# Layer 2 mLSTM decay matrix: running-max rows broadcast by DMA and GpSimd, causal cut applied to the exponentials, replacing the matmul broadcast with an additive mask

A Trainium2 kernel in Tile, reviewed for correctness before it was run.

## The reference

~~~python
import jax
import jax.numpy as jnp
from jax import lax
import numpy as np
D_MODEL = 1024
BATCH = 1
SEQ = 256
DEPTH = 2
N_MIXERS = 2
EPS = 1e-6
A_HEADS = 16
A_GROUPS = 4
A_HEAD_DIM = 64
A_WIDTH = A_HEADS * A_HEAD_DIM
CMP_LEN = 32
CMP_STRIDE = 16
CMP_HIDDEN = 256
SLC_LEN = 64
SLC_TOP = 16
WIN = 512
Q_BLOCK = 64
A_KV_COLS = 6 * A_GROUPS * A_HEAD_DIM
A_SPLITS = (A_WIDTH, A_WIDTH + A_KV_COLS, A_WIDTH + A_KV_COLS + 3 * A_HEADS)
A_IN_COLS = 2 * A_WIDTH + A_KV_COLS + 3 * A_HEADS
B_HEADS = 8
B_QK_DIM = 128
B_V_DIM = 256
B_WIDTH = B_HEADS * B_V_DIM
B_QK_COLS = 2 * B_HEADS * B_QK_DIM
CONV_WIDTH = 4
CHUNK = 64
B_SPLITS = (B_QK_COLS, B_QK_COLS + B_WIDTH, B_QK_COLS + B_WIDTH + B_HEADS,
            B_QK_COLS + B_WIDTH + 2 * B_HEADS, B_QK_COLS + 2 * B_WIDTH + 2 * B_HEADS)
B_IN_COLS = B_QK_COLS + 3 * B_WIDTH + 2 * B_HEADS
kernel_name = 'nsa_mlstm_hybrid_block'
def rmsnorm(x, g):
    xf = x.astype(jnp.float32)
    xf = xf * lax.rsqrt(jnp.mean(xf * xf, axis=-1, keepdims=True) + EPS)
    return xf.astype(x.dtype) * g
def alibi_slopes(n):
    return jnp.asarray(2.0 ** (-8.0 * np.arange(1, n + 1) / n), jnp.float32)
def masked_probs(s, mask):
    s = jnp.where(mask, s, -jnp.inf)
    m = jnp.max(s, axis=-1, keepdims=True)
    m = jnp.where(jnp.isfinite(m), m, 0.0)
    p = jnp.exp(s - m)
    return p / jnp.maximum(jnp.sum(p, axis=-1, keepdims=True), 1e-30)
def selection_overlap(seq):
    n_cmp = seq // CMP_STRIDE - CMP_LEN // CMP_STRIDE + 1
    n_sel = seq // SLC_LEN
    c0 = np.arange(n_cmp)[:, None] * CMP_STRIDE
    s0 = np.arange(n_sel)[None, :] * SLC_LEN
    ov = np.clip(np.minimum(c0 + CMP_LEN, s0 + SLC_LEN) - np.maximum(c0, s0), 0, None)
    return jnp.asarray(ov / CMP_LEN, jnp.float32)
def compress_tokens(kv, pe, w1, b1, w2, b2):
    B, S, G, DH = kv.shape
    r = CMP_LEN // CMP_STRIDE
    n_chunk = S // CMP_STRIDE
    n_cmp = n_chunk - r + 1
    chunks = kv.reshape(B, n_chunk, CMP_STRIDE, G, DH)
    blocks = jnp.concatenate([chunks[:, i:i + n_cmp] for i in range(r)], axis=2) + pe[:, None, :]
    flat = blocks.transpose(0, 1, 3, 2, 4).reshape(B, n_cmp, G, CMP_LEN * DH)
    return jax.nn.gelu(flat @ w1 + b1) @ w2 + b2
def nsa_mixer(h, w_in, cmp_pe, cmp_w1, cmp_b1, cmp_w2, cmp_b2, w_out):
    B, S, _ = h.shape
    G, HG, DH = A_GROUPS, A_HEADS // A_GROUPS, A_HEAD_DIM
    f32 = jnp.float32
    scale = DH ** -0.5
    slopes = alibi_slopes(A_HEADS).reshape(G, HG)
    q, kv, gate_logits, z = jnp.split(h @ w_in, A_SPLITS, axis=-1)
    q = q.reshape(B, S, G, HG, DH)
    kv = kv.reshape(B, S, 6, G, DH)
    t = jnp.arange(S)
    k_cmp = compress_tokens(kv[:, :, 0], cmp_pe[0], cmp_w1[0], cmp_b1[0], cmp_w2[0], cmp_b2[0])
    v_cmp = compress_tokens(kv[:, :, 1], cmp_pe[1], cmp_w1[1], cmp_b1[1], cmp_w2[1], cmp_b2[1])
    n_cmp = k_cmp.shape[1]
    end_c = jnp.arange(n_cmp) * CMP_STRIDE + (CMP_LEN - 1)
    dist_c = (t[:, None] - end_c[None, :]).astype(f32)
    s_cmp = jnp.einsum('bsghd,bcgd->bghsc', q, k_cmp).astype(f32) * scale - slopes[:, :, None, None] * dist_c
    p_cmp = masked_probs(s_cmp, dist_c >= 0)
    o_cmp = jnp.einsum('bghsc,bcgd->bsghd', p_cmp.astype(v_cmp.dtype), v_cmp)
    n_sel = S // SLC_LEN
    n_top = min(SLC_TOP, n_sel)
    imp = jnp.einsum('bghsc,cj->bgsj', p_cmp, selection_overlap(S))
    blk = jnp.arange(n_sel)[None, :]
    cur = (t // SLC_LEN)[:, None]
    forced = (blk == 0) | (blk == cur) | (blk == cur - 1)
    score = jnp.where(forced, jnp.inf, jnp.where(blk <= cur, imp, -jnp.inf))
    _, sel_idx = lax.top_k(score, n_top)
    k_slc = kv[:, :, 2].reshape(B, n_sel, SLC_LEN, G, DH).transpose(0, 3, 1, 2, 4)
    v_slc = kv[:, :, 3].reshape(B, n_sel, SLC_LEN, G, DH).transpose(0, 3, 1, 2, 4)
    gather = jax.vmap(jax.vmap(lambda blocks, ix: blocks[ix]))
    pad = ((0, 0), (WIN, 0), (0, 0), (0, 0))
    k_win = jnp.pad(kv[:, :, 4], pad)
    v_win = jnp.pad(kv[:, :, 5], pad)
    n_qb = S // Q_BLOCK
    q_blocks = jnp.moveaxis(q.reshape(B, n_qb, Q_BLOCK, G, HG, DH), 1, 0)
    idx_blocks = jnp.moveaxis(sel_idx.reshape(B, G, n_qb, Q_BLOCK, n_top), 2, 0)
    def query_block(args):
        j, qb, ib = args
        q0 = j * Q_BLOCK
        tq = q0 + jnp.arange(Q_BLOCK)
        ks = gather(k_slc, ib)
        vs = gather(v_slc, ib)
        key_pos = ib[..., None] * SLC_LEN + jnp.arange(SLC_LEN)
        dist = (tq[None, None, :, None, None] - key_pos).astype(f32)[:, :, None]
        s = jnp.einsum('bqghd,bgqnkd->bghqnk', qb, ks).astype(f32) * scale - slopes[None, :, :, None, None, None] * dist
        p = masked_probs(s.reshape(B, G, HG, Q_BLOCK, -1), (dist >= 0).reshape(B, G, 1, Q_BLOCK, -1))
        o_s = jnp.einsum('bghqm,bgqmd->bqghd', p.astype(vs.dtype), vs.reshape(B, G, Q_BLOCK, -1, DH))
        kw = lax.dynamic_slice_in_dim(k_win, q0, WIN + Q_BLOCK, axis=1)
        vw = lax.dynamic_slice_in_dim(v_win, q0, WIN + Q_BLOCK, axis=1)
        kpos = q0 - WIN + jnp.arange(WIN + Q_BLOCK)
        dist_w = tq[:, None] - kpos[None, :]
        mask_w = (dist_w >= 0) & (dist_w < WIN) & (kpos[None, :] >= 0)
        s = jnp.einsum('bqghd,bkgd->bghqk', qb, kw).astype(f32) * scale - slopes[None, :, :, None, None] * dist_w.astype(f32)
        p = masked_probs(s, mask_w)
        o_w = jnp.einsum('bghqk,bkgd->bqghd', p.astype(vw.dtype), vw)
        return o_s, o_w
    o_slc, o_win = lax.map(query_block, (jnp.arange(n_qb), q_blocks, idx_blocks))
    o_slc = jnp.moveaxis(o_slc, 0, 1).reshape(B, S, G, HG, DH)
    o_win = jnp.moveaxis(o_win, 0, 1).reshape(B, S, G, HG, DH)
    gates = jax.nn.sigmoid(gate_logits).reshape(B, S, 3, G, HG, 1)
    o = gates[:, :, 0] * o_cmp + gates[:, :, 1] * o_slc + gates[:, :, 2] * o_win
    y = o.reshape(B, S, A_WIDTH) * jax.nn.silu(z)
    return y @ w_out
def causal_conv(x, w, b):
    C = x.shape[-1]
    y = lax.conv_general_dilated(x, w[:, None, :], window_strides=(1,), padding=[(CONV_WIDTH - 1, 0)],
                                 dimension_numbers=('NWC', 'WIO', 'NWC'), feature_group_count=C)
    return y + b
def mlstm_chunkwise(q, k, v, i_pre, log_f):
    B, H, S, DK = q.shape
    DV = v.shape[-1]
    N, L = S // CHUNK, CHUNK
    f32 = jnp.float32
    q = q.reshape(B, H, N, L, DK)
    k = k.reshape(B, H, N, L, DK)
    v = v.reshape(B, H, N, L, DV)
    i_pre = i_pre.reshape(B, H, N, L)
    b = jnp.cumsum(log_f.reshape(B, H, N, L), axis=-1)
    g = b[..., -1]
    a = g[..., None] - b + i_pre
    m_loc = jnp.max(a, axis=-1)
    w = jnp.exp(a - m_loc[..., None])
    c_loc = jnp.einsum('bhnlk,bhnlv->bhnkv', k * w[..., None], v)
    n_loc = jnp.einsum('bhnl,bhnlk->bhnk', w, k)
    def step(carry, xs):
        c_st, n_st, m_st = carry
        c_l, n_l, m_l, g_l = xs
        m_new = jnp.maximum(g_l + m_st, m_l)
        s_old = jnp.exp(g_l + m_st - m_new)
        s_new = jnp.exp(m_l - m_new)
        c_next = s_old[..., None, None] * c_st + s_new[..., None, None] * c_l
        n_next = s_old[..., None] * n_st + s_new[..., None] * n_l
        return (c_next, n_next, m_new), (c_st, n_st, m_st)
    init = (jnp.zeros((B, H, DK, DV), f32), jnp.zeros((B, H, DK), f32), jnp.zeros((B, H), f32))
    xs = (jnp.moveaxis(c_loc, 2, 0), jnp.moveaxis(n_loc, 2, 0), jnp.moveaxis(m_loc, 2, 0), jnp.moveaxis(g, 2, 0))
    _, (c_prev, n_prev, m_prev) = lax.scan(step, init, xs)
    c_prev = jnp.moveaxis(c_prev, 0, 2)
    n_prev = jnp.moveaxis(n_prev, 0, 2)
    m_prev = jnp.moveaxis(m_prev, 0, 2)
    causal = jnp.tril(jnp.ones((L, L), bool))
    log_d = jnp.where(causal, b[..., :, None] - b[..., None, :] + i_pre[..., None, :], -jnp.inf)
    m_inter = b + m_prev[..., None]
    m_j = jnp.maximum(jnp.max(log_d, axis=-1), m_inter)
    s = jnp.einsum('bhnjk,bhnsk->bhnjs', q, k) * jnp.exp(log_d - m_j[..., None])
    w_inter = jnp.exp(m_inter - m_j)
    num = jnp.einsum('bhnjs,bhnsv->bhnjv', s, v) + w_inter[..., None] * jnp.einsum('bhnjk,bhnkv->bhnjv', q, c_prev)
    den = jnp.sum(s, axis=-1) + w_inter * jnp.einsum('bhnjk,bhnk->bhnj', q, n_prev)
    h = num / jnp.maximum(jnp.abs(den), jnp.exp(-m_j))[..., None]
    return h.reshape(B, H, S, DV)
def mlstm_mixer(h, w_in, conv_w, conv_b, gate_b, head_g, w_out):
    B, S, _ = h.shape
    H, DK, DV = B_HEADS, B_QK_DIM, B_V_DIM
    f32 = jnp.float32
    qk, v, gi, gf, og, z = jnp.split(h @ w_in, B_SPLITS, axis=-1)
    qk = jax.nn.silu(causal_conv(qk, conv_w, conv_b))
    q, k = jnp.split(qk, 2, axis=-1)
    q = q.reshape(B, S, H, DK).transpose(0, 2, 1, 3).astype(f32)
    k = k.reshape(B, S, H, DK).transpose(0, 2, 1, 3).astype(f32) * (DK ** -0.5)
    v = v.reshape(B, S, H, DV).transpose(0, 2, 1, 3).astype(f32)
    i_pre = (gi + gate_b[0]).astype(f32).transpose(0, 2, 1)
    log_f = jax.nn.log_sigmoid((gf + gate_b[1]).astype(f32)).transpose(0, 2, 1)
    hh = mlstm_chunkwise(q, k, v, i_pre, log_f)
    hh = hh * lax.rsqrt(jnp.mean(hh * hh, axis=-1, keepdims=True) + EPS)
    hh = hh.transpose(0, 2, 1, 3).reshape(B, S, B_WIDTH).astype(h.dtype) * head_g
    y = jax.nn.sigmoid(og) * hh * jax.nn.silu(z)
    return y @ w_out
def setup_inputs(seed: int = 0) -> dict:
    key = jax.random.key(seed)
    ks = jax.random.split(key, 20)
    D = D_MODEL
    n_a = (DEPTH + 1) // 2
    n_b = DEPTH // 2
    def nrm(k, shape, s):
        return jax.random.normal(k, shape, jnp.float32) * s
    x = nrm(ks[0], (BATCH, SEQ, D), 1.0)
    c = nrm(ks[1], (BATCH, D), 1.0)
    ada_w = nrm(ks[2], (DEPTH, D, 3 * D), 0.3 * D ** -0.5)
    ada_b = nrm(ks[3], (DEPTH, 3 * D), 0.01)
    norm_g = 1.0 + nrm(ks[4], (DEPTH, D), 0.02)
    final_g = 1.0 + nrm(ks[5], (D,), 0.02)
    a_w_in = nrm(ks[6], (n_a, D, A_IN_COLS), D ** -0.5)
    a_cmp_pe = nrm(ks[7], (n_a, 2, CMP_LEN, A_HEAD_DIM), 0.1)
    a_cmp_w1 = nrm(ks[8], (n_a, 2, CMP_LEN * A_HEAD_DIM, CMP_HIDDEN), (CMP_LEN * A_HEAD_DIM) ** -0.5)
    a_cmp_b1 = nrm(ks[9], (n_a, 2, CMP_HIDDEN), 0.01)
    a_cmp_w2 = nrm(ks[10], (n_a, 2, CMP_HIDDEN, A_HEAD_DIM), CMP_HIDDEN ** -0.5)
    a_cmp_b2 = nrm(ks[11], (n_a, 2, A_HEAD_DIM), 0.01)
    a_w_out = nrm(ks[12], (n_a, A_WIDTH, D), A_WIDTH ** -0.5)
    b_w_in = nrm(ks[13], (n_b, D, B_IN_COLS), D ** -0.5)
    b_conv_w = nrm(ks[14], (n_b, CONV_WIDTH, B_QK_COLS), CONV_WIDTH ** -0.5)
    b_conv_b = nrm(ks[15], (n_b, B_QK_COLS), 0.01)
    b_i_bias = nrm(ks[16], (n_b, B_HEADS), 0.1)
    b_f_bias = jnp.linspace(3.0, 6.0, B_HEADS, dtype=jnp.float32)[None, :] + nrm(ks[17], (n_b, B_HEADS), 0.1)
    b_gate_b = jnp.stack([b_i_bias, b_f_bias], axis=1)
    b_head_g = 1.0 + nrm(ks[18], (n_b, B_WIDTH), 0.02)
    b_w_out = nrm(ks[19], (n_b, B_WIDTH, D), B_WIDTH ** -0.5)
    return {'x': x, 'c': c, 'ada_w': ada_w, 'ada_b': ada_b, 'norm_g': norm_g, 'final_g': final_g,
            'a_w_in': a_w_in, 'a_cmp_pe': a_cmp_pe, 'a_cmp_w1': a_cmp_w1, 'a_cmp_b1': a_cmp_b1,
            'a_cmp_w2': a_cmp_w2, 'a_cmp_b2': a_cmp_b2, 'a_w_out': a_w_out,
            'b_w_in': b_w_in, 'b_conv_w': b_conv_w, 'b_conv_b': b_conv_b, 'b_gate_b': b_gate_b,
            'b_head_g': b_head_g, 'b_w_out': b_w_out}
def reference(x, c, ada_w, ada_b, norm_g, final_g,
              a_w_in, a_cmp_pe, a_cmp_w1, a_cmp_b1, a_cmp_w2, a_cmp_b2, a_w_out,
              b_w_in, b_conv_w, b_conv_b, b_gate_b, b_head_g, b_w_out):
    for i in range(DEPTH):
        shift, scale, gate = jnp.split(c @ ada_w[i] + ada_b[i], 3, axis=-1)
        h = rmsnorm(x, norm_g[i]) * (1.0 + scale[:, None, :]) + shift[:, None, :]
        li = i // N_MIXERS
        if i % N_MIXERS == 0:
            y = nsa_mixer(h, a_w_in[li], a_cmp_pe[li], a_cmp_w1[li], a_cmp_b1[li],
                          a_cmp_w2[li], a_cmp_b2[li], a_w_out[li])
        else:
            y = mlstm_mixer(h, b_w_in[li], b_conv_w[li], b_conv_b[li], b_gate_b[li],
                            b_head_g[li], b_w_out[li])
        x = x + gate[:, None, :] * y
    return rmsnorm(x, final_g)
_drawn_inputs = setup_inputs
def setup_inputs(seed=0):
    import zlib
    import numpy as np
    out = dict(_drawn_inputs(seed))
    spreads = {}
    factors = {'ada_b': 8.0,
     'norm_g': 8.0,
     'final_g': 7.202,
     'a_cmp_pe': 7.765,
     'a_cmp_b1': 21.575,
     'a_cmp_b2': 42.338,
     'b_conv_b': 200.0,
     'b_head_g': 136.634}
    for name, (base, spread) in spreads.items():
        noise = np.random.default_rng([zlib.crc32(name.encode()), seed]).standard_normal(out[name].shape)
        drawn = base * np.exp(spread * noise) if base else spread * noise
        out[name] = jnp.asarray(drawn.astype(out[name].dtype))
    for name, factor in factors.items():
        out[name] = (out[name] * factor).astype(out[name].dtype)
    return out
~~~

## The kernel before

This version passed the check below.

Parts that the change does not touch are left out, as marked.

~~~python
import numpy as np
import concourse.bacc as bacc
import concourse.bass as bass
import concourse.tile as tile
from concourse import mybir
from concourse.bass_utils import run_bass_kernel_spmd
F32 = mybir.dt.float32
F32R = mybir.dt.float32r
BF16 = mybir.dt.bfloat16
I32 = mybir.dt.int32
AF = mybir.ActivationFunctionType
OP = mybir.AluOpType
AX = mybir.AxisListType
P = 128
SEQ = 256
D = 1024
KC = D // P
SLOPES = [float(np.float32(2.0 ** (-8.0 * h / 16))) for h in range(1, 17)]
BIG = 1e32
class Kernel:
    def __init__(self, nc, tc, t):
        self.nc, self.tc, self.t = nc, tc, t
        self.names = 0
    def nm(self, base):
        self.names += 1
        return f"{base}_{self.names}"
    def bank(self, i):
        return self.pp.tile([P, 512], F32, name=self.nm("bank"), tag=f"b{i}", bufs=1)
    def T(self, pool, shape, dt=F32, tag=None, bufs=1):
        tag = tag or self.nm("one")
        return pool.tile(shape, dt, name=self.nm(tag), tag=tag, bufs=bufs)
    RAW = 10
    SMALL = 12
    WBUF = 6
# ... lines 35 to 54 left out
    def _load_one(self):
# ... lines 56 to 62 left out
        else:
            raw = self.pw.tile([P, 1024], F32, name=self.nm("raw"), tag="raw", bufs=self.RAW)
# ... lines 65 to 75 left out
    def take_raw(self, count):
# ... lines 77 to 87 left out
        return out
    def take(self, hold=False):
        while self.queue[self.pos][0] is None:
            self.pos += 1
# ... lines 92 to 119 left out
    def part_tiles(self, m):
        if m in self.spare:
            return self.spare[m]
        return [self.pw.tile([P, 1024], F32R, name=self.nm(tag), tag=tag, bufs=self.WBUF) for tag in ("wh", "wl")]
# ... lines 124 to 169 left out
    def rms_rsqrt(self, ss, n, bias=None):
        nc, pc = self.nc, self.pc
        bias = self.eps if bias is None else bias
        S = lambda tag: self.T(pc, [P, 2], tag=tag, bufs=2)[:, :n]
        s, v, y, a = S("rq_s"), S("rq_v"), S("rq_y"), S("rq_a")
        nc.scalar.activation(s, ss, AF.Sqrt, scale=1.0 / D, bias=bias)
        nc.vector.tensor_scalar(v, ss, 1.0 / D, bias, op0=OP.mult, op1=OP.add)
        nc.vector.reciprocal(y, s)
        nc.vector.tensor_tensor(a, y, y, op=OP.mult)
# ... lines 179 to 193 left out
    def build(self):
        nc, tc = self.nc, self.tc
        with (
            tc.tile_pool(name="pc", bufs=1) as self.pc,
            tc.tile_pool(name="pw", bufs=1) as self.pw,
            tc.tile_pool(name="pp", bufs=1, space=bass.MemoryType.PSUM) as self.pp,
        ):
            with tc.tile_pool(name="p1", bufs=1) as self.p1:
                self.setup()
                self.layer1()
            with tc.tile_pool(name="p2", bufs=1) as self.p2:
                self.layer2()
    def warm(self, n, i=7):
        b = self.bank(i)
        for _ in range(n):
            self.nc.tensor.matmul(b, self.still[:, 0:P], self.still, start=True, stop=True)
    def setup(self):
        nc, t, pc = self.nc, self.t, self.pc
# ... lines 212 to 222 left out
        g = nc.gpsimd
        still = self.still = self.T(self.p1, [P, 512], BF16, tag="y32", bufs=2)
        nc.vector.memset(still, 0.0)
        self.warm(9)
        self.eps = self.T(pc, [P, 1])
        g.memset(self.eps, 1e-6)
        pra = self.T(self.p1, [57, P])
        prb = self.T(self.p1, [96, P])
        self.ident = self.T(pc, [P, P])
        g.memset(self.ident, 0.0)
        g.affine_select(self.ident, self.ident, pattern=[[-1, P]], compare_op=OP.not_equal, fill=1.0, base=0, channel_multiplier=1)
        self.sel = self.T(pc, [P, P])
        g.memset(self.sel, 0.0)
        for j in range(4):
            g.memset(self.sel[32 * j : 32 * j + 1], 1.0)
        self.b1bc = self.T(self.p1, [P, 256])
        self.b2v = self.T(self.p1, [P, 64])
        self.w2k = self.T(self.p1, [P, 2, 2, 64])
        self.w2v = self.T(self.p1, [P, 2, 64])
        self.bif = self.T(pc, [8, 2])
        for j in range(2):
            g.dma_start(self.bif[:, j : j + 1], t["b_gate_b"][0, j].rearrange("(h o) -> h o", o=1))
        self.int1 = self.T(pc, [P, 8], I32)
        self.intm = self.T(pc, [P, 8], I32)
        g.memset(self.int1, 1)
        g.memset(self.intm, 0x7FFFFFFF)
        self.dm = self.T(self.p1, [P, 4, SEQ])
        for j in range(4):
            g.iota(self.dm[:, j], pattern=[[-1, SEQ]], base=P, channel_multiplier=1, allow_small_or_imprecise_dtypes=True)
            if j:
                g.tensor_scalar(self.dm[:, j], self.dm[:, j], 4.0 ** -j, None, op0=OP.mult)
            g.affine_select(self.dm[:, j], self.dm[:, j], pattern=[[-1, SEQ]], compare_op=OP.is_ge, fill=BIG, base=P, channel_multiplier=1)
        self.dc = self.T(self.p1, [P, 2, 4, 4, 16])
        for a in range(2):
            g.iota(self.dc[:, a].rearrange("p i g s -> p (i g) s"), pattern=[[0, 16], [-16, 16]], base=P * a - 31, channel_multiplier=1, allow_small_or_imprecise_dtypes=True)
            for i in range(4):
                for gg in range(4):
                    g.tensor_scalar(self.dc[:, a, i, gg], self.dc[:, a, i, gg], SLOPES[gg * 4 + i], None, op0=OP.mult)
            g.affine_select(self.dc[:, a].rearrange("p i g s -> p (i g) s"), self.dc[:, a].rearrange("p i g s -> p (i g) s"), pattern=[[0, 16], [-16, 16]], compare_op=OP.is_ge, fill=BIG, base=P * a - 31, channel_multiplier=1)
        m32 = self.T(self.p1, [P, P])
        g.memset(m32, 0.0)
        g.affine_select(m32, m32, pattern=[[1, P]], compare_op=OP.is_ge, fill=-1e30, base=0, channel_multiplier=-1)
        self.mask = self.T(pc, [P, P], BF16)
        self.identb = self.T(pc, [P, P], BF16)
        self.selh = self.T(pc, [P, 8], F32R)
        g.tensor_copy(self.mask, m32)
        g.tensor_copy(self.identb, self.ident)
        nc.vector.tensor_copy(self.selh, self.ident[:, 32:40])
        nc.vector.tensor_copy(self.selh[0:8], self.ident[0:8, 0:8])
        self.slc = self.T(self.p1, [P, 4])
        for i in range(4):
            g.memset(self.slc[:, i : i + 1], SLOPES[i])
        self.prc, self.pra, self.prb = prc, pra, prb
    def small_loads(self):
        nc, t = self.nc, self.t
        row = lambda ap: ap.rearrange("(a p) -> a p", p=P)
        self.small = []
        self.small.append((self.pra[0:32], t["a_cmp_pe"][0].rearrange("j (u r) d -> (j u) (r d)", r=2)))
        self.small.append((self.pra[32:40], row(t["norm_g"][1])))
        self.small.append((self.pra[40:56], row(t["ada_b"][1, 0:2048])))
        for j in range(2):
            self.small.append((self.pra[56:57, 64 * j : 64 * j + 64], t["a_cmp_b2"][0, 0:1]))
        self.small.append((self.prb[0:64], t["b_conv_w"][0].rearrange("j (c p) -> (j c) p", p=P)))
        self.small.append((self.prb[64:80], row(t["b_conv_b"][0])))
        self.small.append((self.prb[80:96], row(t["b_head_g"][0])))
        for j in range(2):
            self.small.append((self.b1bc[64 * j : 64 * j + 64], t["a_cmp_b1"][0, j].partition_broadcast(64)))
        self.small.append((self.b2v, t["a_cmp_b2"][0, 1].partition_broadcast(P)))
        for j in range(2):
            self.small.append((self.w2k[:, :, j], t["a_cmp_w2"][0, 0].rearrange("(a p) d -> p a d", p=P)))
        self.small.append((self.w2v, t["a_cmp_w2"][0, 1].rearrange("(a p) d -> p a d", p=P)))
    def layer1(self):
        nc, t, pc, p1 = self.nc, self.t, self.pc, self.p1
        ident = self.ident
        self.stream_init()
        win = t["a_w_in"][0]
        def rows_stream(kk):
            for kind in "qs" if kk < KC - 1 else "sq":
                c0, c1 = (0, 1024) if kind == "q" else (1024, 1792)
                self.add(kind, [P, c1 - c0], (lambda v: v, win[kk * P : kk * P + P, c0:c1]))
            return [len(self.queue) - 2, len(self.queue) - 1]
        place = []
        for kk in range(KC):
            self.cols_stream(0, kk, P)
            if kk:
                tag, bufs = {3: ("KH", 1), 4: ("KL", 1), 7: ("KH", 1)}.get(kk, ("Q", 4))
                for n in range(2):
                    self.homes[len(self.queue) - 2 + n] = tag, n if bufs == 1 else 0, bufs
# ... lines 311 to 333 left out
    def first_phase(self, place):
        nc, pc, p1, ident = self.nc, self.pc, self.p1, self.ident
        self.explicit = True
        bt = self.bank(6)
        nc.tensor.transpose(bt[:, 0:32], self.prc, ident[:32, :32])
        self.warm(6)
        pca = self.pca = self.T(pc, [P, 96])
        nc.vector.tensor_copy(pca[:, 0:32], bt[:, 0:32])
        self.crep = self.T(pc, [P, KC, 32])
        nc.vector.tensor_copy(self.crep, pca[:, 0:8].unsqueeze(2).to_broadcast([P, 8, 32]))
        nc.vector.tensor_scalar(pca[:, 24:32], pca[:, 24:32], 1.0, None, op0=OP.add)
        xT = self.T(p1, [P, KC, SEQ], tag="xT")
# ... lines 346 to 351 left out
        for cs in (slice(0, P), slice(P, D)):
            nc.vector.tensor_scalar(xn[1][:, cs], self.x[:, 1, cs], r[:, 1:2], None, op0=OP.mult)
            nc.scalar.activation(xn[0][:, cs], self.x[:, 0, cs], AF.Copy, scale=r[:, 0:1])
        def rows(kk):
            bank = self.bank(7)
            self.ada_rows(bank, self.take_raw(2), SEQ)
            A = self.T(pc, [P, 512], tag="adaA", bufs=2)
            nc.vector.tensor_copy(A[:, :SEQ], bank[:, :SEQ])
            return A
        def modulate(kk, A, lo=None):
            cols = self.ada_sums(A, 8, 16, 24, kk, 7, "cols", 1)
            nc.scalar.activation(self.hh[:, kk], xT[:, kk], AF.Identity, bias=cols[:, 0:1], scale=cols[:, 1:2])
            h32 = self.T(p1, [P, SEQ], tag="y32", bufs=2)
            if lo:
# ... lines 366 to 370 left out
        def transposed(kc, n, b):
            b = b.rearrange("p (k m) -> p k m", k=n)
            for k in range(n):
                for a in range(2):
                    nc.tensor.transpose(b[:, k, a * P : a * P + P], xn[a][:, (kc + k) * P : (kc + k) * P + P], ident)
            return xT[:, kc : kc + n], b
        def parameters():
            bt = self.bank(7)
            nc.tensor.transpose(bt[:, 0:57], self.pra, ident[:57, :57])
            nc.tensor.transpose(bt[:, 64:160], self.prb, ident[:96, :96])
            nc.vector.tensor_copy(pca[:, 32:89], bt[:, 0:57])
            nc.vector.tensor_scalar(pca[:, 80:88], pca[:, 80:88], 1.0, None, op0=OP.add)
# ... lines 383 to 385 left out
        def proj(kk):
            for n, c0 in ((8, 0), (6, 4)) if kk < KC - 1 else ((6, 4), (8, 0)):
                wh, wl = self.take()
                for m in range(3):
                    for ch in range(n):
                        out = acc[c0 + ch // 2][:, (ch % 2) * 256 : (ch % 2) * 256 + 256]
                        w, h = ((wh, self.hh), (wl, self.hh), (wh, self.hl))[m]
                        nc.tensor.matmul(out, w[:, ch * P : ch * P + P], h[:, kk], start=(kk == 0 and m == 0 and ch % 2 == 0), stop=(kk == 7 and m == 2), skip_group_check=True)
                        yield
        bank, raws = self.bank(7), self.take_raw(2)
# ... lines 396 to 400 left out
        A = self.T(pc, [P, 512], tag="adaA", bufs=2)
# ... lines 402 to 407 left out
        copies.append(transposed(5, 1, b6[:, SEQ:]))
        self.guests_in = True
        for n in range(2):
            nc.scalar.activation(*copies[n], AF.Copy)
# ... lines 412 to 416 left out
        for kk in range(KC):
            for n, _ in enumerate(proj(kk)):
                if (kk, n) == (6, 34):
                    parameters()
                if kk < KC - 1:
                    if n == (9 if kk else 17):
                        A = rows(kk + 1)
# ... lines 424 to 435 left out
    def evac_cmp(self, accs):
        nc, p1 = self.nc, self.p1
        self.E, self.F = [], {}
        for n, acc in enumerate(accs):
            E = self.T(p1, [P, 4, 17, 8], tag="tz", bufs=2)
# ... lines 441 to 448 left out
    def embed(self, n, o):
        F = self.F[n, o] = self.T(self.p1, [P, 8, 4, 16], tag="PT", bufs=4)
        pe = self.pca[:, 32 + 16 * n + 8 * o : 40 + 16 * n + 8 * o]
        self.nc.vector.tensor_tensor(F.rearrange("p u g s -> p g s u"), self.E[n][:, :, o : 16 + o], pe.unsqueeze(1).unsqueeze(1).to_broadcast([P, 4, 16, 8]), op=OP.add)
    def dup_split(self, K, br, acc):
        nc = self.nc
        KH, KL = K
# ... lines 456 to 461 left out
        for K in (KH, KL):
            for half in range(2):
                nc.gpsimd.dma_start(sl(K, 1 - half, half), sl(K, half, half))
    def gemm_tok(self, out, wh, wl, kk, a, first, last):
        nc = self.nc
        sl = slice(a * P, a * P + P)
# ... lines 468 to 470 left out
    def nsa(self, acc):
        nc, t, p1, pc, ident = self.nc, self.t, self.p1, self.pc, self.ident
        KH = self.KH = self.T(p1, [P, 4, 512], F32R, tag="KH")
        KL = self.KL = self.T(p1, [P, 4, 512], F32R, tag="KL")
        V = self.V = [self.T(p1, [P, 2, SEQ]) for _ in range(2)]
        G = self.G = self.T(p1, [P, 2, 48])
        self.gate0, self.cols1 = self.T(pc, [P, D], tag="gate"), []
        Q = self.Q = []
# ... lines 479 to 800 left out
    def gate_steps(self, n, bi):
# ... lines 802 to 806 left out
        A = self.T(self.pc, [P, 512], tag="adaA", bufs=2)
# ... lines 808 to 815 left out
    def cols_steps(self, s, bi):
# ... lines 817 to 821 left out
        A = self.T(self.pc, [P, 512], tag="adaA", bufs=2)
# ... lines 823 to 826 left out
    def S(self, n):
        nc, p1 = self.nc, self.p1
        i, gp = n // 2, n % 2
        Q, KH, KL = self.Q[i], self.KH, self.KL
# ... lines 831 to 965 left out
    def gate_stream(self, l, n):
        for j in range(4):
            src = self.t["ada_w"][l, 256 * j : 256 * j + 256, 2048 + 512 * n : 2560 + 512 * n].rearrange("(k p) m -> p k m", p=P)
            self.add(None, [P, 2, 512], (lambda v: v, src))
    def gate_sums(self, n, bias, ones, out, bi):
        nc = self.nc
        acc, src = self.T(self.pc, [P, 512], tag="adaA", bufs=2), bias[:, 512 * n : 512 * n + 512]
# ... lines 973 to 983 left out
    def gate_rows(self, l, n, out, bi):
# ... lines 985 to 990 left out
        A = self.T(self.pc, [P, 512], tag="adaA", bufs=2)
# ... lines 992 to 995 left out
        nc.vector.tensor_copy(out[:, 512 * n : 512 * n + 512], bank)
    def out_proj(self, pieces, N, parts, rows, pin=False):
        nc = self.nc
        def mm(k, wh, wl, a, c0, c1, out, pin=False):
            yh, yl = rows(k)
            sl = slice(a * P, a * P + P)
# ... lines 1002 to 1034 left out
    def boundary(self):
        self.turn()
        self.explicit = False
    def turn(self):
        nc, pc, p1, pieces = self.nc, self.pc, self.p1, self.pieces
# ... lines 1040 to 1051 left out
        held = {}
        def last(a, half, ks):
            for k in ks:
                self.out_mm(k, *held[k], a, *pieces[a][half])
        def square(a, half):
# ... lines 1057 to 1059 left out
            nc.scalar.activation(xn[a, half], self.x[:, a, halves[half]], AF.Square, accum_out=ss[a][:, half : half + 1])
        def scale(a):
            r = self.rms_rsqrt(ss[a][:, 1:2], 1, ss[a][:, 2:3])
            nc.scalar.activation(xn[a, 0], self.x[:, a, halves[0]], AF.Copy, scale=r)
            nc.vector.tensor_scalar(xn[a, 1], self.x[:, a, halves[1]], r, None, op0=OP.mult)
        h32 = {}
        def transposed(a):
            for k4 in range(2):
                b = self.bank(4 - 4 * a + k4)
                h32[a, k4] = b, self.T(p1, [P, 544], tag="tz", bufs=2)[:, :512].rearrange("p (k m) -> p k m", k=4)
                for k in range(4):
                    nc.tensor.transpose(b[:, k * P : k * P + P], xn[a, k4][:, k * P : k * P + P], self.ident)
        def modulate(a):
            for k4 in range(2):
                b, h = h32[a, k4]
                for k in range(4):
# ... lines 1076 to 1080 left out
                    else:
                        nc.scalar.activation(h[:, k], b[:, k * P : k * P + P], AF.Identity, bias=sh, scale=sc)
        def rounded(a):
            for k4 in range(2):
# ... lines 1085 to 1092 left out
        def products(out, blocks, a, n, ms=range(3)):
            per = 1024 // n
            for m in ms:
                for k0, (wh, wl) in blocks:
                    for k in range(min(per, KC - k0)):
                        l, w = ((self.hh, wh), (self.hl, wh), (self.hh, wl))[m if n == 512 else (0, 2, 1)[m]]
                        nc.tensor.matmul(out, l[:, k0 + k, a * P : a * P + P], w[:, k * n : k * n + n], start=(k0 + k == 0 and m == 0),
                                         stop=(k0 + k == KC - 1 and m == 2), skip_group_check=True)
        held[2] = self.take()
        for n in range(4):
            self.T_pair(7, n // 2, n % 2)
            if n < 2:
                self.split_next()
            last(n % 2, n // 2, [2])
        for k in range(3, 8):
            held[k] = self.take(hold=True)
        self.PV(7)
        self.gated(3)
# ... lines 1111 to 1113 left out
        for a in range(2):
            for half in range(2):
                last(a, half, [3])
        for half in range(2):
            last(0, half, [4, 5])
        for half in range(2):
            last(0, half, [6, 7])
        hi(3)
        square(0, 0)
# ... lines 1123 to 1125 left out
        A = self.T(pc, [P, 512], tag="adaA", bufs=2)
        nc.scalar.activation(A, bank, AF.Copy)
        for half in range(2):
            last(1, half, [4, 5])
        scale(0)
        lo(3)
        self.cols1.append(self.ada_sums(A, 64, 72, 80, 3, 6, "cols1", 2))
        transposed(0)
        for half in range(2):
            last(1, half, [6, 7])
        modulate(0)
        hi(4)
# ... lines 1138 to 1144 left out
        products(bs[0][:, 0:272], first, 0, 272, (0, 1))
        scale(1)
        lo(4)
        w = [(2 * n, self.take(hold=True)) for n in range(2)]
        hi(5)
        vs = [self.bank(4 + a) for a in range(2)]
# ... lines 1151 to 1159 left out
        lo(5)
        w.append((4, self.take(hold=True)))
        products(vs[0], w[2:], 0, 512, (0, 1))
        products(bs[1][:, 0:272], first, 1, 272)
        GT = self.T(pc, [P, 2, 16])
        for a in range(2):
            nc.vector.tensor_copy(GT[:, a], bs[a][:, 256:272])
        def todo():
            products(vs[0], w[2:], 0, 512, (2,))
            w.append((6, self.take(hold=True)))
            products(vs[0], w[3:], 0, 512)
            products(vs[1], w, 1, 512)
        self.begun = (bs, GT), (vs, todo)
    def tok_unit(self, outs, chunkwise=False):
        n = int(outs[0].shape[1])
        per = 1024 // n
        held = []
        for k0 in range(0, KC, per):
            w = self.take(hold=bool(held))
            todo = [(a, w, k0 + k, k) for a in range(2) for k in range(min(per, KC - k0))]
            if chunkwise:
                held += [x for x in todo if x[0]]
                todo = [x for x in todo if not x[0]]
            if k0 + per >= KC:
                todo += held
            for a, (hi, lo), kk, k in todo:
                sl = slice(k * n, k * n + n)
                self.gemm_tok(outs[a], hi[:, sl], lo[:, sl], kk, a, first=(kk == 0), last=(kk == KC - 1))
    def ws_unit(self, b):
        for k in range(2):
            wh, wl = self.take()
            for ch in range(2):
                for k4 in range(4):
                    sl = slice(k4 * 256 + ch * P, k4 * 256 + ch * P + P)
                    self.gemm_ws(b[:, ch * 256 : ch * 256 + 256], wh[:, sl], wl[:, sl], 4 * k + k4, first=(k == 0 and k4 == 0 and ch == 0), last=(k == 1 and k4 == 3))
    def next_bank(self):
        self.units = getattr(self, "units", -1) + 1
        return self.bank((6, 7, 4, 5, 0, 1)[self.units % 6])
    def layer2(self):
        nc, t, pc, p2, ident = self.nc, self.t, self.pc, self.p2, self.ident
        pcb = self.pcb
        g = nc.gpsimd
        V = self.T(p2, [P, 2, 8, 258], F32R, tag="V")
        VL = [self.T(p2, [P, 2, 258], F32R, tag=f"num{h}") for h in range(8)]
        NUM = {}
        den = self.T(p2, [P, 2, 8])
        g.memset(V.bitcast(F32)[:, :, :, 256:258], 1.0)
        for h in range(8):
            g.memset(VL[h].bitcast(F32)[:, :, 256:258], 0.0)
        def values(a, hs, src):
            nc.scalar.activation(V[:, a, hs, 0:256], src, AF.Copy)
            for j, h in enumerate(range(8)[hs]) if isinstance(hs, slice) else ((None, hs),):
                s = src if j is None else src[:, j]
                nc.vector.tensor_sub(VL[h][:, a, 0:256], s, V[:, a, h, 0:256].bitcast(F32))
        mask, identb, selh = self.mask, self.identb, self.selh
        def v_unit(h, n):
            if n == 1:
                b = self.next_bank()
                self.tok_unit([b[:, a * 256 : a * 256 + 256] for a in range(2)], chunkwise=True)
                values(slice(0, 2), h, b.rearrange("p (a d) -> p a d", a=2))
                return
            bs = [self.next_bank() for _ in range(2)]
            self.tok_unit(bs)
            for a in range(2):
                values(a, slice(h, h + 2), bs[a].rearrange("p (h d) -> p h d", h=2))
        (bs, GT), (vs, todo) = self.begun
        for a in range(2):
            values(a, 7, bs[a][:, 0:256])
        todo()
        for a in range(2):
            values(a, slice(0, 2), vs[a].rearrange("p (h d) -> p h d", h=2))
        rows = self.T(p2, [8, 9, SEQ], tag="QK")
        gi, xf, e, u, sp, d, ones, Fc, M = [rows[:, n] for n in range(9)]
        nM = self.T(p2, [P, 384], F32R)
        GF = self.T(p2, [P, 2, 2, 8])
        g.memset(ones, 1.0)
        g.memset(nM.bitcast(F32), 0.0)
        bg, bt = self.bank(2), self.bank(3)
        with self.tc.high_priority():
            for a in range(2):
                for n in range(2):
                    c = n * SEQ + a * P
                    nc.tensor.transpose(bg[0:8, c : c + P], GT[:, a, 8 * n : 8 * n + 8], ident)
            nc.vector.tensor_scalar(xf, bg[0:8, SEQ:], self.bif[:, 1:2], None, op0=OP.add)
            nc.vector.tensor_scalar(gi, bg[0:8, 0:SEQ], self.bif[:, 0:1], None, op0=OP.add)
            nc.scalar.activation(e, xf, AF.Abs)
            nc.scalar.activation(e, e, AF.Exp, scale=-1.0)
            nc.vector.tensor_scalar(u, e, 1.0, None, op0=OP.add)
            nc.scalar.activation(sp, u, AF.Ln)
            nc.vector.scalar_tensor_tensor(d, u, -1.0, e, op0=OP.add, op1=OP.subtract)
            nc.vector.reciprocal(u, u)
            nc.vector.tensor_tensor(d, d, u, op=OP.mult)
            nc.vector.tensor_sub(sp, sp, d)
            nc.vector.scalar_tensor_tensor(sp, xf, 0.0, sp, op0=OP.min, op1=OP.subtract)
            nc.vector.tensor_tensor_scan(Fc, ones, sp, 0.0, OP.mult, OP.add)
            nc.vector.tensor_sub(gi, gi, Fc)
            nc.vector.tensor_tensor_scan(M, ones, gi, 0.0, OP.mult, OP.max)
            nc.vector.tensor_scalar(nM[0:8, 0:SEQ], M, -1.0, None, op0=OP.mult)
            nc.vector.scalar_tensor_tensor(nM[32:40, 0:SEQ], M, -1.0, nM[0:8, 0:SEQ].bitcast(F32), op0=OP.mult, op1=OP.subtract)
            nc.vector.tensor_copy(nM[0:40, SEQ:384], nM[0:40, P:SEQ].bitcast(F32))
            for a in range(2):
                nc.tensor.transpose(bt[:, 8 * a : 8 * a + 8], gi[:, a * P : a * P + P], ident[:8, :8])
            nc.vector.tensor_copy(GF[:, 0].rearrange("p a h -> p (a h)"), bt[:, 0:16])
        DT = self.T(p2, [P, 8, 384], tag="DT")
        with self.tc.high_priority():
            for h in range(8):
                b = self.bank(2 + h % 2)
                nc.tensor.matmul(b[:, 0:384], selh[:, h : h + 1].to_broadcast([P, P]), nM, start=True, stop=False, skip_group_check=True)
                nc.tensor.matmul(b[:, 0:P], identb, mask, start=False, stop=False, skip_group_check=True)
                nc.tensor.matmul(b[:, SEQ:384], identb, mask, start=False, stop=True, skip_group_check=True)
                nc.scalar.activation(DT[:, h, 0:SEQ], b[:, 0:SEQ], AF.Exp, bias=GF[:, 0, 0, h : h + 1])
                last = nc.scalar.activation(DT[:, h, SEQ:384], b[:, SEQ:384], AF.Exp, bias=GF[:, 0, 1, h : h + 1])
        v_unit(2, 2)
        nc.vector.tensor_tensor(M, M, Fc, op=OP.add)
        nc.vector.tensor_scalar(M, M, -88.0, None, op0=OP.max)
        last = nc.scalar.activation(M, M, AF.Exp, scale=-1.0)
        b = self.bank(2)
        for a in range(2):
            nc.tensor.transpose(b[:, 8 * a : 8 * a + 8], M[:, a * P : a * P + P], ident[:8, :8])
        nc.vector.tensor_copy(GF[:, 1].rearrange("p a h -> p (a h)"), b[:, 0:16])
        QK = self.T(p2, [P, 16, SEQ], tag="QK")
        ss = self.T(p2, [P, 2, 8])
        def conv_unit(c):
            b = self.next_bank()
            self.ws_unit(b)
            acc = self.T(p2, [P, 2, SEQ], tag="conv", bufs=2)
            for j in range(2):
                ch = 2 * c + j
                nc.scalar.activation(acc[:, j], b[:, SEQ * j : SEQ * j + SEQ], AF.Identity, bias=pcb[:, 64 + ch : 65 + ch], scale=pcb[:, 48 + ch : 49 + ch])
            for s in range(1, 4):
                for j in range(2):
                    ch = 2 * c + j
                    w = pcb[:, 16 * (3 - s) + ch : 16 * (3 - s) + ch + 1]
                    nc.vector.scalar_tensor_tensor(acc[:, j, s:], b[:, SEQ * j : SEQ * j + SEQ - s], w, acc[:, j, s:], op0=OP.mult, op1=OP.add)
            with self.tc.issue_after(last.ins):
                nc.scalar.activation(QK[:, 2 * c : 2 * c + 2], acc, AF.Silu)
        def head(h):
            b = self.bank(2 + h % 2)
            q, k = QK[:, h], QK[:, 8 + h]
            nc.tensor.matmul(b[:, 0:SEQ], k[:, 0:P], q, start=True, stop=True)
            nc.tensor.matmul(b[:, SEQ:384], k[:, P:SEQ], q[:, P:SEQ], start=True, stop=True)
            pt = DT[:, h]
            nc.vector.scalar_tensor_tensor(pt, b[:, 0:384], 128.0 ** -0.5, pt, op0=OP.mult, op1=OP.mult)
            ph = self.T(p2, [P, 384], F32R, tag="ph", bufs=2)
            pl = self.T(p2, [P, 384], F32R, tag="pl", bufs=2)
            nc.scalar.activation(ph, pt, AF.Copy)
            nc.vector.tensor_sub(pl, pt, ph.bitcast(F32))
            n0, n1 = self.bank(4 + 2 * (h % 2)), self.bank(5 + 2 * (h % 2))
            for n, terms in ((n0, ((0, 0),)), (n1, ((P, 0), (SEQ, 1)))):
                todo = [x for c, a in terms for x in ((ph, c, V[:, a, h]), (ph, c, VL[h][:, a]), (pl, c, V[:, a, h]))]
                for m, (w, c, v) in enumerate(todo):
                    nc.tensor.matmul(n[:, 0:258], w[:, c : c + P], v, start=(m == 0), stop=(m == len(todo) - 1))
            NUM[h] = self.T(p2, [P, 2, 258], tag=f"num{h}")
            for a, n in enumerate((n0, n1)):
                nc.vector.tensor_copy(NUM[h][:, a, 0:256], n[:, 0:256])
                nc.vector.tensor_copy(den[:, a, h : h + 1], n[:, 256:257])
                junk = self.T(p2, [P, SEQ], tag="sqj", bufs=2)
                nc.scalar.activation(junk, NUM[h][:, a, 0:256], AF.Square, accum_out=ss[:, a, h : h + 1])
        rf = self.T(p2, [P, 2, 8])
        def factor(b4):
            hs = slice(4 * b4, 4 * b4 + 4)
            S = lambda tag: self.T(p2, [P, 2, 4], tag=tag, bufs=2)
            dn, v = S("dn"), S("fv")
            nc.vector.scalar_tensor_tensor(dn, den[:, :, hs], -1.0, den[:, :, hs], op0=OP.mult, op1=OP.max)
            nc.vector.tensor_tensor(dn, dn, GF[:, 1, :, hs], op=OP.max)
            nc.vector.reciprocal(dn, dn)
            nc.vector.tensor_tensor(v, ss[:, :, hs], dn, op=OP.mult)
# ... lines 1327 to 1330 left out
        for h in range(4):
# ... lines 1332 to 1335 left out
            if h == 2:
                v_unit(6, 1)
        yh = self.T(p2, [P, 16, SEQ], F32R, tag="QK")
        yl = None
        def og_unit(bs):
            self.tok_unit(bs)
            tg = self.T(p2, [P, 2, 512], tag="tg")
            for a in range(2):
                nc.scalar.activation(tg[:, a], bs[a], AF.Tanh, scale=0.5)
            return tg
        def z_post(n, tg, bs):
            sz = self.T(p2, [P, 2, 512], tag="sz", bufs=2)
            for a in range(2):
                silu = nc.scalar.activation(sz[:, a], bs[a], AF.Silu)
                nc.vector.scalar_tensor_tensor(sz[:, a], tg[:, a], 1.0, sz[:, a], op0=OP.add, op1=OP.mult)
            for h in range(2 * n, 2 * n + 2):
                for a in range(2):
                    o = sz[:, a, 256 * (h % 2) : 256 * (h % 2) + 256]
                    nc.vector.scalar_tensor_tensor(o, NUM[h][:, a, 0:256], rf[:, a, h : h + 1], o, op0=OP.mult, op1=OP.mult)
            if n == 3:
                with self.tc.issue_after(silu.ins):
                    nc.scalar.activation(rf[:, 0, 0:1], self.eps, AF.Sqrt)
            return sz
        def y_unit(h, y):
            b = self.bank(6)
            for c in range(2):
                for a in range(2):
                    nc.tensor.transpose(b[:, c * SEQ + a * P : c * SEQ + a * P + P], y[:, a, 256 * (h % 2) + c * P : 256 * (h % 2) + c * P + P], ident)
            for c in range(2):
                nc.scalar.activation(yh[:, 2 * h + c], b[:, c * SEQ : c * SEQ + SEQ], AF.Copy, scale=pcb[:, 80 + 2 * h + c : 81 + 2 * h + c])
            for c in range(2):
                k = 2 * h + c
                hg = pcb[:, 80 + k : 81 + k]
                nc.vector.scalar_tensor_tensor(yl[:, k], b[:, c * SEQ : c * SEQ + SEQ], hg, yh[:, k].bitcast(F32), op0=OP.mult, op1=OP.subtract)
        ys = {}
        for n in range(2):
# ... lines 1372 to 1379 left out
            ys[n] = z_post(n, tg, bs)
        yl = self.T(p2, [P, 16, SEQ], F32R, tag="V")
        late = self.T(p2, [P, 3, D], tag="DT")
        finalg, xo = late[:, 0], late[:, 1:3]
        nc.gpsimd.dma_start(finalg, t["final_g"].partition_broadcast(P))
        cuts = ((0, 512, 0), (512, 1024, 1)), ((0, 512, 2), (512, 768, 3), (768, 1024, 7))
        pieces = [[(c0, c1, self.bank(b)[:, 0 : c1 - c0]) for c0, c1, b in cut] for cut in cuts]
# ... lines 1387 to 1389 left out
        def project(parts):
            for a, c0, c1, out in self.out_proj(pieces, 16, parts, rows, True):
                if c0 == 0:
                    v, part = self.eps, None
                cs, n = slice(c0, c1), c1 - c0
                xs = self.x[:, a, cs]
                self.residual(p2, self.gate1, a, c0, c1, out)
                if part:
                    nc.vector.scalar_tensor_tensor(part[1], part[0], 1.0 / D, v, op0=OP.mult, op1=OP.add)
                    v = part[1]
                ss = self.T(p2, [P, 2], tag="ss", bufs=5)
                if a and c1 == D:
                    sq = self.T(p2, [P, 512], tag="conv", bufs=2)[:, :n]
                    nc.vector.tensor_tensor_reduce(sq, xs, xs, 1.0, 0.0, OP.mult, OP.add, ss[:, 0:1])
                else:
# ... lines 1405 to 1410 left out
                r = ss[:, 1:2]
                nc.scalar.activation(r, ss[:, 0:1], AF.Sqrt, scale=1.0 / D, bias=v)
                nc.vector.reciprocal(r, r)
                o = t["out"][0, a * P : a * P + P]
                if a:
                    nc.scalar.activation(xo[:, a, 0:512], xo[:, a, 0:512], AF.Copy, scale=r)
                    nc.vector.scalar_tensor_tensor(xo[:, a, 512:], self.x[:, a, 512:], r, finalg[:, 512:], op0=OP.mult, op1=OP.mult)
                    nc.scalar.dma_start(o[:, 0:512], xo[:, a, 0:512])
                    nc.sync.dma_start(o[:, 512:], xo[:, a, 512:])
                else:
                    for os in (slice(0, 512), slice(512, D)):
                        nc.scalar.activation(xo[:, a, os], xo[:, a, os], AF.Copy, scale=r)
                        nc.sync.dma_start(o[:, os], xo[:, a, os])
        self.gate1 = self.T(pc, [P, D], tag="gate")
        ones = self.T(p2, [P, P], F32R)
        bias = self.T(p2, [P, D])
        g.memset(ones.bitcast(F32), 1.0)
        g.memset(bias, 0.0)
        nc.gpsimd.dma_start(bias[0:1], t["ada_b"][1:2, 2048:3072])
        for n in range(2, 4):
            self.gate_sums(n - 2, bias, ones, self.gate1, 6)
            bs = wide_bs()
            tg = og_unit(bs)
# ... lines 1434 to 1455 left out
        with self.tc.manual_schedule(engines={mybir.EngineType.DVE, mybir.EngineType.Activation}):
            project(range(12, 16))
    def gemm_ws(self, out, wh, wl, kk, first, last, skip=True):
        nc = self.nc
        nc.tensor.matmul(out, wh, self.hh[:, kk], start=first, stop=False, skip_group_check=skip)
        nc.tensor.matmul(out, wh, self.hl[:, kk], start=False, stop=False, skip_group_check=skip)
        nc.tensor.matmul(out, wl, self.hh[:, kk], start=False, stop=last, skip_group_check=skip)
    def ada_cols(self, raws, g0, b0, s0, s, bi, tag, w):
# ... lines 1464 to 1467 left out
        A = self.T(self.pc, [P, 512], tag="adaA", bufs=2)
        nc.vector.tensor_copy(A[:, :n], bank[:, :n])
        return self.ada_sums(A, g0, b0, s0, s, bi, tag, w)
    def ada_sums(self, A, g0, b0, s0, s, bi, tag, w, full=False):
        nc, pca = self.nc, self.pca
        n = 2 * w * P
# ... lines 1474 to 1483 left out
def build(nc, tc, arrays):
    t = {}
    for name, a in arrays.items():
        t[name] = nc.dram_tensor("in_" + name, a.shape, F32, kind="ExternalInput").ap()
    t["out"] = nc.dram_tensor("out", (1, SEQ, D), F32, kind="ExternalOutput").ap()
# ... lines 1489 to 1497 left out
~~~

## The change

The decay matrix `DT` needs each head's running maximum `M` on all 128 partitions. Instead of splitting `-M` into two F32R parts and broadcasting it by selector matmuls, the rows are gathered onto one partition by two DMAs and spread by `partition_broadcast` straight into `DT`. ScalarE then forms `exp(gi - M)` in place with `scale=-1.0` and the per-key bias, and two `affine_select` calls clear the entries above the causal diagonal. This removes 24 matmuls, the PSUM round trip and the constants `mask`, `identb`, `selh` and `nM`.

~~~diff
--- before.py
+++ after.py
@@ -258,18 +258,8 @@
             for i in range(4):
                 for gg in range(4):
                     g.tensor_scalar(self.dc[:, a, i, gg], self.dc[:, a, i, gg], SLOPES[gg * 4 + i], None, op0=OP.mult)
             g.affine_select(self.dc[:, a].rearrange("p i g s -> p (i g) s"), self.dc[:, a].rearrange("p i g s -> p (i g) s"), pattern=[[0, 16], [-16, 16]], compare_op=OP.is_ge, fill=BIG, base=P * a - 31, channel_multiplier=1)
-        m32 = self.T(self.p1, [P, P])
-        g.memset(m32, 0.0)
-        g.affine_select(m32, m32, pattern=[[1, P]], compare_op=OP.is_ge, fill=-1e30, base=0, channel_multiplier=-1)
-        self.mask = self.T(pc, [P, P], BF16)
-        self.identb = self.T(pc, [P, P], BF16)
-        self.selh = self.T(pc, [P, 8], F32R)
-        g.tensor_copy(self.mask, m32)
-        g.tensor_copy(self.identb, self.ident)
-        nc.vector.tensor_copy(self.selh, self.ident[:, 32:40])
-        nc.vector.tensor_copy(self.selh[0:8], self.ident[0:8, 0:8])
         self.slc = self.T(self.p1, [P, 4])
         for i in range(4):
             g.memset(self.slc[:, i : i + 1], SLOPES[i])
         self.prc, self.pra, self.prb = prc, pra, prb
@@ -1210,9 +1200,8 @@
             nc.scalar.activation(V[:, a, hs, 0:256], src, AF.Copy)
             for j, h in enumerate(range(8)[hs]) if isinstance(hs, slice) else ((None, hs),):
                 s = src if j is None else src[:, j]
                 nc.vector.tensor_sub(VL[h][:, a, 0:256], s, V[:, a, h, 0:256].bitcast(F32))
-        mask, identb, selh = self.mask, self.identb, self.selh
         def v_unit(h, n):
             if n == 1:
                 b = self.next_bank()
                 self.tok_unit([b[:, a * 256 : a * 256 + 256] for a in range(2)], chunkwise=True)
@@ -1229,12 +1218,11 @@
         for a in range(2):
             values(a, slice(0, 2), vs[a].rearrange("p (h d) -> p h d", h=2))
         rows = self.T(p2, [8, 9, SEQ], tag="QK")
         gi, xf, e, u, sp, d, ones, Fc, M = [rows[:, n] for n in range(9)]
-        nM = self.T(p2, [P, 384], F32R)
+        flat = [self.T(p2, [P, 2, 512], tag="sz", bufs=2)[0:1].rearrange("p a (b k) -> p (a b) k", b=2) for _ in range(2)]
         GF = self.T(p2, [P, 2, 2, 8])
         g.memset(ones, 1.0)
-        g.memset(nM.bitcast(F32), 0.0)
         bg, bt = self.bank(2), self.bank(3)
         with self.tc.high_priority():
             for a in range(2):
                 for n in range(2):
@@ -1253,23 +1241,22 @@
             nc.vector.scalar_tensor_tensor(sp, xf, 0.0, sp, op0=OP.min, op1=OP.subtract)
             nc.vector.tensor_tensor_scan(Fc, ones, sp, 0.0, OP.mult, OP.add)
             nc.vector.tensor_sub(gi, gi, Fc)
             nc.vector.tensor_tensor_scan(M, ones, gi, 0.0, OP.mult, OP.max)
-            nc.vector.tensor_scalar(nM[0:8, 0:SEQ], M, -1.0, None, op0=OP.mult)
-            nc.vector.scalar_tensor_tensor(nM[32:40, 0:SEQ], M, -1.0, nM[0:8, 0:SEQ].bitcast(F32), op0=OP.mult, op1=OP.subtract)
-            nc.vector.tensor_copy(nM[0:40, SEQ:384], nM[0:40, P:SEQ].bitcast(F32))
+            for n in range(2):
+                g.dma_start(flat[n], M[4 * n : 4 * n + 4])
             for a in range(2):
                 nc.tensor.transpose(bt[:, 8 * a : 8 * a + 8], gi[:, a * P : a * P + P], ident[:8, :8])
             nc.vector.tensor_copy(GF[:, 0].rearrange("p a h -> p (a h)"), bt[:, 0:16])
         DT = self.T(p2, [P, 8, 384], tag="DT")
         with self.tc.high_priority():
+            for n in range(2):
+                g.partition_broadcast(DT[:, 4 * n : 4 * n + 4, 0:SEQ], flat[n], channels=P)
             for h in range(8):
-                b = self.bank(2 + h % 2)
-                nc.tensor.matmul(b[:, 0:384], selh[:, h : h + 1].to_broadcast([P, P]), nM, start=True, stop=False, skip_group_check=True)
-                nc.tensor.matmul(b[:, 0:P], identb, mask, start=False, stop=False, skip_group_check=True)
-                nc.tensor.matmul(b[:, SEQ:384], identb, mask, start=False, stop=True, skip_group_check=True)
-                nc.scalar.activation(DT[:, h, 0:SEQ], b[:, 0:SEQ], AF.Exp, bias=GF[:, 0, 0, h : h + 1])
-                last = nc.scalar.activation(DT[:, h, SEQ:384], b[:, SEQ:384], AF.Exp, bias=GF[:, 0, 1, h : h + 1])
+                nc.scalar.activation(DT[:, h, SEQ:384], DT[:, h, P:SEQ], AF.Exp, scale=-1.0, bias=GF[:, 0, 1, h : h + 1])
+                last = nc.scalar.activation(DT[:, h, 0:SEQ], DT[:, h, 0:SEQ], AF.Exp, scale=-1.0, bias=GF[:, 0, 0, h : h + 1])
+            for c in (0, SEQ):
+                g.affine_select(DT[:, :, c : c + P], DT[:, :, c : c + P], pattern=[[0, 8], [1, P]], compare_op=OP.is_ge, fill=0.0, base=0, channel_multiplier=-1)
         v_unit(2, 2)
         nc.vector.tensor_tensor(M, M, Fc, op=OP.add)
         nc.vector.tensor_scalar(M, M, -88.0, None, op0=OP.max)
         last = nc.scalar.activation(M, M, AF.Exp, scale=-1.0)
~~~

## The check

The check is the build for the chip, then a run in the instruction-level simulator with its race detector on. The run must end, and the outputs must be finite and agree with the reference within bounds. The ways it can end:

A. it passes
B. a data race: two accesses to the same memory (SBUF, PSUM or DRAM) that nothing orders, a PSUM bank conflict among them
C. a semaphore race: a wait that different increments can meet, or an increment or clear that is not ordered with a wait and can change what the wait sees
D. deadlock or hang: instructions wait on each other for ever, whether the build finds the cycle, the simulator stops, or the run times out
E. NaN or inf turns up in an output or on the way
F. wrong values: finite, but they differ from the reference by more than the check allows
G. a read of memory that was never written or still holds another tile's data, or an access out of bounds
H. the build refuses the kernel: no space, an operand or instruction that the hardware rules do not allow, or a check of the builder such as low-precision accumulation
I. the chip stops the program with an error

## The review, before the run

**Layout.** Partition s is the key. Columns 0:256 of `DT[:, h]` pair queries 0..255 with keys 0..127, and columns 256:384 pair queries 128..255 with keys 128..255. `DT[:, h, SEQ:384]` is computed from `DT[:, h, P:SEQ]` before the in-place Exp overwrites that source. Both run on ScalarE, and Tile tracks the WAR. The bias columns `GF[:, 0, 0, h]` and `GF[:, 0, 1, h]` match the two key blocks. Safe.

**Causal cut.** `pattern=[[0, 8], [1, P]]` with `channel_multiplier=-1` and `is_ge` keeps j >= p and fills 0 elsewhere, at c = 0 and c = 256. Columns 128:256 need no cut. The selection is right, and `head(h)` reads `DT` only after it through tracked dependencies.

**DMA and flat tiles.** `flat[n]` is `[1, 4, 256]` on partition 0 and the source `M[4 * n : 4 * n + 4]` is `[4, 256]`. Each has 1024 elements in the same order. The ranks differ, so a strict shape check in the builder could refuse it. The later `tensor_tensor(M, M, Fc)` must wait for the DMA reads, which Tile records. Reuse of tag `QK` waits for the release of `rows`.

**Slots.** `flat` takes both `sz` slots. Its first writes precede those of `z_post`, and it is released after the two broadcasts, so there is no cycle. Only written bytes are read. SBUF use falls.

**PSUM.** Banks 2 and 3 lose work. The uses `bg`, `bt`, the M transpose and `head` keep their order.

**GpSimd.** `partition_broadcast` writes a strided output, rows of 256 in a pitch of 384. Whether it accepts a 3-D strided output is a small build risk. The removed constants could also have a user in the lines left out.

**Numerics of the Exp: the least trusted place.** The old code added -1e30 to the forbidden triangle before Exp, so those entries became 0. The new code evaluates `exp(gi[s] - M[t])` on the whole square first.

- For t >= s, `M[t] >= gi[s]`, so the result is at most 1.
- For t < s nothing bounds it. `gi = i_pre - Fc`, and `Fc` is the cumulative sum of log sigmoid, so `gi` climbs with s.

The size follows from the inputs. `norm_g` is scaled by 8, so h has rms near 8.4. `b_w_in` has standard deviation D^-0.5, so the forget logits spread by about 8 around a bias of 3 to 6.

The mean of log sigmoid is then about -2.1 per token at bias 3 and -1.2 at bias 6. Correlation between tokens after layer 1 can shift single heads, but not all eight.

Over 127 positions `gi[127] - M[0]` reaches about 150 to 270. fp32 exp overflows near 88.7, so the upper corners of both diagonal blocks become +inf in `DT` for several heads.

`affine_select` selects rather than multiplies, so it would replace inf by 0 and the final numbers would be right. The infinities are still written by `nc.scalar.activation(DT[:, h, 0:SEQ], ..., AF.Exp, scale=-1.0, ...)` and read by `affine_select`. A simulator that demands finite values at each instruction stops there. If it inspects only outputs, the kernel passes. A clamp of the argument, or the select moved in front of Exp with a large positive fill in M, would remove the doubt.

**Precision elsewhere.** M is now carried as plain fp32 rather than as two F32R parts, which is no worse. `last` is rebound later as before.

Chances: A 0.34, B 0.03, C 0.01, D 0.03, E 0.42, F 0.04, G 0.02, H 0.10, I 0.01.

Forecast: E

## The result

The version produced NaN or inf.

~~~text
NonfiniteError: dt.float32@DT_577_2991_set+128:[[3072, 128], [1, 128]]_acted has 3653 nonfinite elements, 22.296142578125%
~~~

## The repair

A later version passed the same check. Against the failing version:

~~~diff
--- before.py
+++ after.py
@@ -1244,24 +1244,25 @@
             nc.vector.tensor_tensor_scan(M, ones, gi, 0.0, OP.mult, OP.max)
             for n in range(2):
                 g.dma_start(flat[n], M[4 * n : 4 * n + 4])
             for a in range(2):
                 nc.tensor.transpose(bt[:, 8 * a : 8 * a + 8], gi[:, a * P : a * P + P], ident[:8, :8])
             nc.vector.tensor_copy(GF[:, 0].rearrange("p a h -> p (a h)"), bt[:, 0:16])
         DT = self.T(p2, [P, 8, 384], tag="DT")
         with self.tc.high_priority():
             for n in range(2):
-                g.partition_broadcast(DT[:, 4 * n : 4 * n + 4, 0:SEQ], flat[n], channels=P)
+                hs = slice(4 * n, 4 * n + 4)
+                g.partition_broadcast(DT[:, hs, 0:SEQ], flat[n], channels=P)
+                for c0, c in ((P, SEQ), (0, 0)):
+                    g.affine_select(DT[:, hs, c : c + P], DT[:, hs, c0 : c0 + P], pattern=[[0, 4], [1, P]], compare_op=OP.is_ge, fill=1e30, base=0, channel_multiplier=-1)
             for h in range(8):
-                nc.scalar.activation(DT[:, h, SEQ:384], DT[:, h, P:SEQ], AF.Exp, scale=-1.0, bias=GF[:, 0, 1, h : h + 1])
-                last = nc.scalar.activation(DT[:, h, 0:SEQ], DT[:, h, 0:SEQ], AF.Exp, scale=-1.0, bias=GF[:, 0, 0, h : h + 1])
-            for c in (0, SEQ):
-                g.affine_select(DT[:, :, c : c + P], DT[:, :, c : c + P], pattern=[[0, 8], [1, P]], compare_op=OP.is_ge, fill=0.0, base=0, channel_multiplier=-1)
+                for a, c in enumerate((slice(0, SEQ), slice(SEQ, 384))):
+                    last = nc.scalar.activation(DT[:, h, c], DT[:, h, c], AF.Exp, scale=-1.0, bias=GF[:, 0, a, h : h + 1])
         v_unit(2, 2)
         nc.vector.tensor_tensor(M, M, Fc, op=OP.add)
         nc.vector.tensor_scalar(M, M, -88.0, None, op0=OP.max)
         last = nc.scalar.activation(M, M, AF.Exp, scale=-1.0)
         b = self.bank(2)
         for a in range(2):
             nc.tensor.transpose(b[:, 8 * a : 8 * a + 8], M[:, a * P : a * P + P], ident[:8, :8])
         nc.vector.tensor_copy(GF[:, 1].rearrange("p a h -> p (a h)"), b[:, 0:16])
         QK = self.T(p2, [P, 16, SEQ], tag="QK")
~~~

## Why

**The fault.** The change runs Exp over entries that the causal cut has not yet removed:

`nc.scalar.activation(DT[:, h, SEQ:384], DT[:, h, P:SEQ], AF.Exp, scale=-1.0, bias=GF[:, 0, 1, h : h + 1])`

This computes exp(gi[s] - M[t]) for key s and query t, on the full 128 x 128 square. `M` is the running maximum of `gi`, started at 0. For t >= s the argument is at most 0, and Exp returns at most 1. For t < s nothing bounds it, because `gi` has had the cumulative log forget gate `Fc` subtracted (`nc.vector.tensor_sub(gi, gi, Fc)`) and climbs along the sequence. Once the argument passes about 88.7, fp32 exp is +inf. The two `affine_select` calls that would write 0 there come only after the loop over heads.

The version before added `mask` (-1e30) in PSUM ahead of Exp, so Exp gave 0 for these entries.

**The message.** The name gives a view of `DT` at offset 128, with pitch 3072 = 8 x 384 and 128 columns. That is `DT[:, 0, P:SEQ]`, the input of the loop's first activation at h = 0. The suffix `_acted` reads as the value after the function.

128 x 128 is 16384, and 3653 / 16384 is the printed 22.296 %. The forbidden triangle holds 128 x 127 / 2 = 8128 entries, so 3653 fits inside it. If every pair with s - t >= 43 overflowed, the count would be 85 x 86 / 2 = 3655. That corresponds to a climb of about 88.7 / 43, or 2.1 per token. The linear model is an inference, but it fits head 0, whose forget bias is centred on 3, the lowest of the eight.

**Other sources ruled out.** Bytes left unwritten by `partition_broadcast` would be a read of memory that was never written, which is outcome G and not this one. The repair keeps the same DMAs into `flat`, and its broadcast has the same source and destination: `g.partition_broadcast(DT[:, hs, 0:SEQ], flat[n], channels=P)`. That version passed. `gi` and `M` are computed as in the version before, which also passed.

**The repair.** The curing lines put `affine_select` before Exp with `fill=1e30`, for `((P, SEQ), (0, 0))`. A forbidden entry then holds M = 1e30, so Exp sees gi - 1e30 and gives 0. The first pair copies columns 128:256 into 256:384 while selecting. The second selects columns 0:128 in place. Columns 128:256 themselves need no cut, since they pair queries 128..255 with keys 0..127.

The removal of the late `fill=0.0` selects belongs to the same move. This is a cure: the infinities are no longer computed, rather than overwritten afterwards.

The new Exp loop reads and writes the same columns because the copy now happens in the select. That follows from the repair but is not what stops the overflow. Grouping the selects by half (`hs`, four heads at a time) has nothing to do with the fault.

**Not settled.** The message does not say inf or NaN; +inf follows from the arithmetic. Whether the failing version would have ended with right values had the simulator let it continue is not run. The counts for the other heads and for block 0 are not shown.

## On a chip

The chip would also overflow in Exp: the Trainium skill's "ScalarE: Activation LUTs" says exp overflows far positive, and the argument comes from the code. Whether the output would be wrong depends on whether the later `affine_select` discards the infinity and writes 0. No page or run shown settles that, so on the chip the harm may be nil.

## The review in hindsight

The review forecast E and named the cause. The deciding step was "For t < s nothing bounds it", followed by an estimate of the climb from the input scales. Its figure of about 2.1 per token at bias 3 agrees with the rate that the reported count implies for head 0. It left open whether the finite check applies to each instruction or only to the outputs, and gave E 0.42 against A 0.34. The wording of outcome E, "in an output or on the way", already pointed to the first. Its second suggestion, the select moved ahead of Exp with a large positive fill in M, is the repair that passed.

One difference, not an error, since the review named both diagonal blocks: the line it quoted as the writer of the infinities is the `DT[:, h, 0:SEQ]` activation. The loop issues the `SEQ:384` activation first, and the message matches that one's input at h = 0.

## What to carry to other kernels

When a causal mask moves from before an exponential to after it, bound the argument on the masked side as well. A running maximum bounds only the entries that it covers. Put the select on the argument, with a fill that, after the scale and its sign, drives Exp to 0, so that the masked entries give 0 and not an infinity. In this run the simulator stopped on the result of an activation and not on an output, so an infinity that a later select would overwrite can still fail the run.
